# Rescheduling expert row gathering, selection transposes and output additions in the MoE phase

A Trainium2 kernel in raw Bass, reviewed for correctness before it was run.

## The reference

~~~python
import jax, jax.numpy as jnp
from jax import lax
import numpy as np
D_MODEL = 1024
BATCH = 1
SEQ = 256
DEPTH = 2
N_A_LAYERS = DEPTH // 2
N_B_LAYERS = DEPTH - N_A_LAYERS
N_DENSE = (DEPTH + 1) // 2
N_MOE = DEPTH // 2
D_RNN = D_MODEL
RNN_BLOCKS = 8
RNN_BLOCK_W = D_RNN // RNN_BLOCKS
CONV_W = 4
LRU_C = 8.0
HEAD_DIM = 64
N_Q_HEADS = D_MODEL // HEAD_DIM
N_KV_HEADS = 4
GROUP = N_Q_HEADS // N_KV_HEADS
WINDOW = 128
BLOCK = 128
ROPE_THETA = 10000.0
D_FF = 3 * D_MODEL
N_EXPERTS = 8
TOP_K = 2
D_FF_EXPERT = 7 * D_MODEL // 2
EPS = 1e-6
F32 = jnp.float32
kernel_name = "hybrid_rglru_yoco_swa_sink_moe"
def rms_norm(x, g):
    x32 = x.astype(F32)
    y = x32 * lax.rsqrt(jnp.mean(x32 * x32, axis=-1, keepdims=True) + EPS)
    return (y * g.astype(F32)).astype(x.dtype)
def modulate(x, g, shift, scale):
    return rms_norm(x, g) * (1 + scale[:, None, :]) + shift[:, None, :]
def rope_tables(positions, dtype):
    inv = ROPE_THETA ** (-jnp.arange(0, HEAD_DIM, 2, dtype=F32) / HEAD_DIM)
    ang = positions.astype(F32)[..., None] * inv
    return jnp.cos(ang)[:, :, None, :].astype(dtype), jnp.sin(ang)[:, :, None, :].astype(dtype)
def rotary(x, cos, sin):
    x1, x2 = jnp.split(x, 2, axis=-1)
    return jnp.concatenate([x1 * cos - x2 * sin, x2 * cos + x1 * sin], axis=-1)
def rglru_mixer(h, w_in, conv_w, conv_b, gx_w, gx_b, ga_w, ga_b, lam, w_out):
    bsz, seq, _ = h.shape
    xb, yb = jnp.split(h @ w_in, 2, axis=-1)
    xp = jnp.pad(xb, ((0, 0), (CONV_W - 1, 0), (0, 0)))
    xc = conv_b + xp[:, 0:seq] * conv_w[0]
    for k in range(1, CONV_W):
        xc = xc + xp[:, k:k + seq] * conv_w[k]
    xblk = xc.reshape(bsz, seq, RNN_BLOCKS, RNN_BLOCK_W)
    r_gate = jax.nn.sigmoid((jnp.einsum('bsnc,ncd->bsnd', xblk, ga_w).reshape(bsz, seq, D_RNN) + ga_b).astype(F32))
    i_gate = jax.nn.sigmoid((jnp.einsum('bsnc,ncd->bsnd', xblk, gx_w).reshape(bsz, seq, D_RNN) + gx_b).astype(F32))
    log_a = -LRU_C * r_gate * jax.nn.softplus(-lam.astype(F32))
    a = jnp.exp(log_a)
    b = jnp.sqrt(-jnp.expm1(2.0 * log_a)) * (i_gate * xc.astype(F32))
    def combine(left, right):
        a1, b1 = left
        a2, b2 = right
        return a1 * a2, a2 * b1 + b2
    _, hs = lax.associative_scan(combine, (a, b), axis=1)
    return (hs.astype(h.dtype) * jax.nn.gelu(yb)) @ w_out
def band_mask(nblk):
    n = jnp.arange(nblk)[:, None, None]
    i = jnp.arange(BLOCK)[None, :, None]
    j = jnp.arange(2 * BLOCK)[None, None, :]
    s = n * BLOCK - BLOCK + j
    d = n * BLOCK + i - s
    return (d >= 0) & (d < WINDOW) & (s >= 0)
def shared_kv(x, c_act, kv_norm, kv_ada_w, kv_ada_b, w_kv, k_norm, cos, sin):
    bsz, seq, _ = x.shape
    shift, scale = jnp.split(c_act @ kv_ada_w + kv_ada_b, 2, axis=-1)
    h = modulate(x, kv_norm, shift, scale)
    k, v = jnp.split(h @ w_kv, 2, axis=-1)
    k = k.reshape(bsz, seq, N_KV_HEADS, HEAD_DIM)
    v = v.reshape(bsz, seq, N_KV_HEADS, HEAD_DIM)
    k = rotary(rms_norm(k, k_norm), cos, sin)
    nblk = seq // BLOCK
    def to_windows(t):
        tb = t.reshape(bsz, nblk, BLOCK, N_KV_HEADS, HEAD_DIM).transpose(1, 0, 2, 3, 4)
        prev = jnp.concatenate([jnp.zeros_like(tb[:1]), tb[:-1]], axis=0)
        return jnp.concatenate([prev, tb], axis=2)
    return to_windows(k), to_windows(v)
def swa_sink_attention(h, w_q, q_norm, sinks, w_o, k_win, v_win, mask, cos, sin):
    bsz, seq, _ = h.shape
    nblk = seq // BLOCK
    q = (h @ w_q).reshape(bsz, seq, N_Q_HEADS, HEAD_DIM)
    q = rotary(rms_norm(q, q_norm), cos, sin)
    qb = q.reshape(bsz, nblk, BLOCK, N_KV_HEADS, GROUP, HEAD_DIM).transpose(1, 0, 2, 3, 4, 5)
    sink = sinks.astype(F32).reshape(N_KV_HEADS, GROUP)
    scale = HEAD_DIM ** -0.5
    def block_attn(args):
        qi, ki, vi, mi = args
        s = jnp.einsum('bqkgd,bskd->bkgqs', qi, ki).astype(F32) * scale
        s = jnp.where(mi[None, None, None], s, -jnp.inf)
        sink_col = jnp.broadcast_to(sink[None, :, :, None, None], s.shape[:-1] + (1,))
        p = jax.nn.softmax(jnp.concatenate([s, sink_col], axis=-1), axis=-1)[..., :-1]
        return jnp.einsum('bkgqs,bskd->bqkgd', p.astype(vi.dtype), vi)
    o = lax.map(block_attn, (qb, k_win, v_win, mask))
    o = o.transpose(1, 0, 2, 3, 4, 5).reshape(bsz, seq, N_Q_HEADS * HEAD_DIM)
    return o @ w_o
def swiglu(h, w_gu, w_down):
    g, u = jnp.split(h @ w_gu, 2, axis=-1)
    return (jax.nn.silu(g) * u) @ w_down
def moe_swiglu(h, w_router, w_gu, w_down):
    bsz, seq, d = h.shape
    t = h.reshape(-1, d)
    logits = (t @ w_router).astype(F32)
    top_v, top_i = lax.top_k(logits, TOP_K)
    top_w = jax.nn.softmax(top_v, axis=-1)
    gates = jnp.sum(jax.nn.one_hot(top_i, N_EXPERTS, dtype=F32) * top_w[..., None], axis=1)
    out = jnp.zeros_like(t)
    for e in range(N_EXPERTS):
        out = out + gates[:, e:e + 1].astype(t.dtype) * swiglu(t, w_gu[e], w_down[e])
    return out.reshape(bsz, seq, d)
def setup_inputs(seed: int = 0) -> dict:
    key = jax.random.key(seed)
    ks = iter(jax.random.split(key, 40))
    nrm = lambda shape, s: jax.random.normal(next(ks), shape, F32) * s
    gain = lambda shape: 1.0 + 0.05 * jax.random.normal(next(ks), shape, F32)
    D = D_MODEL
    x = nrm((BATCH, SEQ, D), 1.0)
    c = nrm((BATCH, D), 1.0)
    offs = jax.random.randint(next(ks), (BATCH, 1), 0, 1024, dtype=jnp.int32)
    positions = (offs + jnp.arange(SEQ, dtype=jnp.int32)[None, :]).astype(jnp.int32)
    ada_w = nrm((DEPTH, D, 6 * D), 0.1 * D ** -0.5)
    ada_b = nrm((DEPTH, 6 * D), 0.02)
    mix_norm = gain((DEPTH, D))
    ffn_norm = gain((DEPTH, D))
    a_w_in = nrm((N_A_LAYERS, D, 2 * D_RNN), D ** -0.5)
    a_conv_w = nrm((N_A_LAYERS, CONV_W, D_RNN), CONV_W ** -0.5)
    a_conv_b = nrm((N_A_LAYERS, D_RNN), 0.02)
    a_gx_w = nrm((N_A_LAYERS, RNN_BLOCKS, RNN_BLOCK_W, RNN_BLOCK_W), RNN_BLOCK_W ** -0.5)
    a_gx_b = nrm((N_A_LAYERS, D_RNN), 0.02)
    a_ga_w = nrm((N_A_LAYERS, RNN_BLOCKS, RNN_BLOCK_W, RNN_BLOCK_W), RNN_BLOCK_W ** -0.5)
    a_ga_b = nrm((N_A_LAYERS, D_RNN), 0.02)
    u = jax.random.uniform(next(ks), (N_A_LAYERS, D_RNN), F32, 0.9, 0.999)
    sig = u ** (1.0 / LRU_C)
    a_lambda = jnp.log(sig) - jnp.log1p(-sig)
    a_w_out = nrm((N_A_LAYERS, D_RNN, D), D_RNN ** -0.5)
    kv_norm = gain((D,))
    kv_ada_w = nrm((D, 2 * D), 0.1 * D ** -0.5)
    kv_ada_b = nrm((2 * D,), 0.02)
    w_kv = nrm((D, 2 * N_KV_HEADS * HEAD_DIM), D ** -0.5)
    k_norm = gain((HEAD_DIM,))
    b_w_q = nrm((N_B_LAYERS, D, N_Q_HEADS * HEAD_DIM), D ** -0.5)
    b_q_norm = gain((N_B_LAYERS, HEAD_DIM))
    b_sinks = nrm((N_B_LAYERS, N_Q_HEADS), 1.0)
    b_w_o = nrm((N_B_LAYERS, N_Q_HEADS * HEAD_DIM, D), (N_Q_HEADS * HEAD_DIM) ** -0.5)
    f_w_gu = nrm((N_DENSE, D, 2 * D_FF), D ** -0.5)
    f_w_down = nrm((N_DENSE, D_FF, D), D_FF ** -0.5)
    m_router = nrm((N_MOE, D, N_EXPERTS), D ** -0.5)
    m_w_gu = nrm((N_MOE, N_EXPERTS, D, 2 * D_FF_EXPERT), D ** -0.5)
    m_w_down = nrm((N_MOE, N_EXPERTS, D_FF_EXPERT, D), D_FF_EXPERT ** -0.5)
    return {"x": x, "c": c, "positions": positions, "ada_w": ada_w, "ada_b": ada_b,
            "mix_norm": mix_norm, "ffn_norm": ffn_norm, "a_w_in": a_w_in, "a_conv_w": a_conv_w,
            "a_conv_b": a_conv_b, "a_gx_w": a_gx_w, "a_gx_b": a_gx_b, "a_ga_w": a_ga_w,
            "a_ga_b": a_ga_b, "a_lambda": a_lambda, "a_w_out": a_w_out, "kv_norm": kv_norm,
            "kv_ada_w": kv_ada_w, "kv_ada_b": kv_ada_b, "w_kv": w_kv, "k_norm": k_norm,
            "b_w_q": b_w_q, "b_q_norm": b_q_norm, "b_sinks": b_sinks, "b_w_o": b_w_o,
            "f_w_gu": f_w_gu, "f_w_down": f_w_down, "m_router": m_router, "m_w_gu": m_w_gu,
            "m_w_down": m_w_down}
def reference(x, c, positions, ada_w, ada_b, mix_norm, ffn_norm, a_w_in, a_conv_w, a_conv_b,
              a_gx_w, a_gx_b, a_ga_w, a_ga_b, a_lambda, a_w_out, kv_norm, kv_ada_w, kv_ada_b,
              w_kv, k_norm, b_w_q, b_q_norm, b_sinks, b_w_o, f_w_gu, f_w_down, m_router,
              m_w_gu, m_w_down):
    cos, sin = rope_tables(positions, x.dtype)
    c_act = jax.nn.silu(c)
    mask = band_mask(x.shape[1] // BLOCK)
    k_win = None
    v_win = None
    for l in range(DEPTH):
        mod = c_act @ ada_w[l] + ada_b[l]
        sh1, sc1, g1, sh2, sc2, g2 = jnp.split(mod, 6, axis=-1)
        if l < N_A_LAYERS:
            h = modulate(x, mix_norm[l], sh1, sc1)
            y = rglru_mixer(h, a_w_in[l], a_conv_w[l], a_conv_b[l], a_gx_w[l], a_gx_b[l],
                            a_ga_w[l], a_ga_b[l], a_lambda[l], a_w_out[l])
        else:
            if l == N_A_LAYERS:
                k_win, v_win = shared_kv(x, c_act, kv_norm, kv_ada_w, kv_ada_b, w_kv, k_norm, cos, sin)
            bi = l - N_A_LAYERS
            h = modulate(x, mix_norm[l], sh1, sc1)
            y = swa_sink_attention(h, b_w_q[bi], b_q_norm[bi], b_sinks[bi], b_w_o[bi],
                                   k_win, v_win, mask, cos, sin)
        x = x + (1 + g1[:, None, :]) * y
        h = modulate(x, ffn_norm[l], sh2, sc2)
        if l % 2 == 0:
            y = swiglu(h, f_w_gu[l // 2], f_w_down[l // 2])
        else:
            y = moe_swiglu(h, m_router[l // 2], m_w_gu[l // 2], m_w_down[l // 2])
        x = x + (1 + g2[:, None, :]) * y
    return x
_drawn_inputs = setup_inputs
def setup_inputs(seed=0):
    import zlib
    import numpy as np
    out = dict(_drawn_inputs(seed))
    spreads = {}
    factors = {'a_gx_b': 4.029, 'a_ga_b': 19.016, 'b_sinks': 21.918, 'k_norm': 3.33, 'b_q_norm': 8.0}
    for name, (base, spread) in spreads.items():
        noise = np.random.default_rng([zlib.crc32(name.encode()), seed]).standard_normal(out[name].shape)
        drawn = base * np.exp(spread * noise) if base else spread * noise
        out[name] = __import__('jax').numpy.asarray(drawn.astype(out[name].dtype))
    for name, factor in factors.items():
        out[name] = (out[name] * factor).astype(out[name].dtype)
    return out
~~~

## The kernel before

This version passed the check below.

Parts that the change does not touch are left out, as marked.

~~~python
import math
from contextlib import ExitStack
import concourse.bass as bass
from concourse import mybir
F32 = mybir.dt.float32
I32 = mybir.dt.int32
F32R = mybir.dt.float32r
BF16 = mybir.dt.bfloat16
ALU = mybir.AluOpType
ACT = mybir.ActivationFunctionType
AX = mybir.AxisListType
P = 128
D = 1024
SEQ = 256
KC = D // P
NB = SEQ // P
D_FF = 3 * D
FE = 7 * D // 2
E = 8
HD = 64
NH = D // HD
NKV = 4
EPS = 1e-6
LRU_C = 8.0
CAP = 96
NBLK = -(-SEQ // CAP)
RING = 7
WB = 4
SLOT = 4096
UC = 512
PAIRS_DENSE = D_FF // (2 * P)
TB = 32
TBLKS = CAP // TB
SW = FE // 2
SUPERS = FE // SW
ROWS = SW // P
SEG = SW // 4
PER_SET = 8
UNITS = 3 * SUPERS * PER_SET
SLOTS = 18
JOB_SLOTS = 16
FIRST = 0
SORTED = E - 1
SLOT_RANK = (0, 3, 4, 1, 5, 6, 2)
FEW = 3
CAP_FEW = 64
BLOCKS = [TBLKS] + [2 if r < FEW else TBLKS for r in SLOT_RANK]
ROW_TURN = 3
ROW_PICK = 4
ADD_STEP = 3
NEG = -1e30
TWO_PI = (6.28125, 0.0019350051879882812, 3.019916050561733e-07)
class Signal:
    def __init__(self, sem):
        self.sem, self.n = sem, 0
    def up(self, ins):
        ins.then_inc(self.sem, 1)
        self.n += 1
def build(nc, x, c, positions, inv_freq, ada_w, ada_b, mix_norm, ffn_norm, a_w_in, a_conv_w, a_conv_b,
          a_gx_w, a_gx_b, a_ga_w, a_ga_b, a_lambda, a_w_out, kv_norm, kv_ada_w, kv_ada_b, w_kv,
          k_norm, b_w_q, b_q_norm, b_sinks, b_w_o, f_w_gu, f_w_down, m_router, m_w_gu, m_w_down, out):
    ctx = ExitStack()
    with ctx:
        def sb(name, shape, dt=F32):
            return ctx.enter_context(nc.sbuf_tensor(name, shape, dt))
        def sem(name):
            return ctx.enter_context(nc.semaphore(name))
        ring_all = sb("ring", [P, RING * SLOT])
        ring = [ring_all[:, i * SLOT:(i + 1) * SLOT] for i in range(RING)]
        xT = sb("xT", [P, KC, SEQ])
        A = sb("A", [P, KC, SEQ])
        cols = sb("cols", [P, 224])
        mod = sb("mod", [P, 112])
        aff = sb("aff", [P, 40])
        gate1 = sb("gate1", [P, 32])
        cact = sb("cact", [P, 8])
        lru = sb("lru", [P, 8, 8])
# ... lines 78 to 116 left out
        psum = ctx.enter_context(nc.psum_tensor("psum", [P, 8, 512], F32))
        bank = [psum[:, i, :] for i in range(8)]
        with ExitStack() as region:
            def shared(name, shape, dt=F32):
                return region.enter_context(nc.sbuf_tensor(name, shape, dt))
            H = shared("H", [P, KC, SEQ])
            G = shared("G", [P, KC, SEQ])
            B = shared("B", [P, KC, SEQ])
            C = shared("C", [P, KC, SEQ])
# ... lines 126 to 140 left out
        with ExitStack() as region:
# ... lines 142 to 149 left out
            ring_more = shared("ring_more", [P, 2 * SW])
            pick = shared("pick", [P, NB, E, CAP])
        ada_acc = lambda v: (sqb if v % 4 < 2 else qw)[:, v % 2, :]
        cpad = dup[:, 0:32 * KC].rearrange("p (k m) -> p k m", k=KC)
# ... lines 154 to 162 left out
        PT = flat(G)[:, 0:12 * P].rearrange("p (b n) -> p b n", b=4)
        htok = A[:, :, :].rearrange("p k n -> p (k n)").rearrange("p (b n) -> p b n", b=NB)
        xin = Dd[:, :, :].rearrange("p k n -> p (k n)").rearrange("p (b n) -> p b n", b=NB)
        rt_aff = H[:, 0, 0:KC * E].rearrange("p (k e) -> p k e", k=KC)
# ... lines 167 to 173 left out
        selg = rms[:, 0:NB * CAP].rearrange("p (b n) -> p b n", b=NB)
        selT = rstd[0:CAP, :]
        back = silu[:, :, :].rearrange("p b n -> p (b n)")
        square = lambda i: rt[:, 0:7, :, :].rearrange("p a b e -> p (a b e)")[
# ... lines 178 to 181 left out
        CA_BIAS, CA_MIX = 0, 112
        CB = P
        CB_FFN, CB_KVN, CB_CONVW, CB_CONVB, CB_GXB, CB_GAB, CB_LAM, CB_C = (
            CB, CB + 16, CB + 24, CB + 56, CB + 64, CB + 72, CB + 80, CB + 88)
        NB_ROWS = 96
# ... lines 187 to 272 left out
        rank_ready = sem("rank_ready")
        pick_ready = sem("pick_ready")
        xrow_tp = sem("xrow_tp")
        xrow_done = sem("xrow_done")
        out_set = sem("out_set")
        turn_mm = sem("turn_mm")
        turn_set = sem("turn_set")
        add_mm = sem("add_mm")
        added = sem("added")
        cpad_ready = sem("cpad_ready")
# ... lines 283 to 286 left out
        g2_done = sem("g2_done")
        rows_mm = sem("rows_mm")
        xe_scaled = sem("xe_scaled")
        y_moved = sem("y_moved")
        y_ready = sem("y_ready")
        y_plain = sem("y_plain")
        sel_ready = sem("sel_ready")
# ... lines 294 to 299 left out
        silu_ready = sem("silu_ready")
        hs_ready = sem("hs_ready")
        hT_ready = sem("hT_ready")
        back_mm = sem("back_mm")
# ... lines 304 to 307 left out
        def moe_part(gu, down, kind, t, c):
            if kind == "d":
                rows_of = down[SW * t:SW * t + SW, :].rearrange("(p i) n -> p (i n)", p=P)
                return rows_of[:, SW * c:SW * c + SW]
            c0 = SW * t + (FE if kind == "u" else 0)
            return gu[c * P:(c + 1) * P, c0:c0 + SW]
        def job_raw(slot):
            return ring_all[:, SW * slot:SW * slot + SW]
        def job_pair(gu, down, kind, t, c, i):
            at = SW * (i % JOB_SLOTS)
            dst = ring_all[:, at:at + 2 * SW]
            if kind == "d":
                rows_of = down[SW * t:SW * t + SW, :].rearrange("(p i) n -> p (i n)", p=P)
                return dst, rows_of[:, SW * c:SW * c + 2 * SW]
            c0 = SW * t + (FE if kind == "u" else 0)
            return (dst.rearrange("p (k n) -> p k n", k=2),
# ... lines 324 to 337 left out
        def unit(name, parts, used_by):
            name_of[name] = len(units)
            units.append(parts)
            last_use.append(used_by)
        def task_end(T):
            return acc_full[T % 2], ACC_FULL_AT[T]
        ACC_FULL_AT = {T: T // 2 + 1 for T in range(10)}
        ADA_IN_DENSE = 15
        ADA_ROWS = 4
        TURNED = range(10, 26)
# ... lines 348 to 351 left out
        def moe_order(experts):
            prev = None
            for e in range(experts):
                for t in range(SUPERS):
                    yield "g", e, t
                    yield "u", e, t
# ... lines 358 to 372 left out
        DSTEPS = len(dense_steps)
# ... lines 374 to 392 left out
        ADA_LATE = [v for v in range(10, 10 + ADA_IN_DENSE) if ada_turn_at_step.get(v, DSTEPS) >= DSTEPS]
# ... lines 394 to 456 left out
        ACC_FREE_AT = {T: T // 2 + 1 for T in range(6)}
# ... lines 458 to 499 left out
        CONSTS = 15 + SORTED
# ... lines 501 to 506 left out
        ROWS_ON_SP = 5
        block = ctx.enter_context(nc.Block())
        @block.sync
        def _(sp):
# ... lines 511 to 543 left out
            for p, (n, i) in enumerate(pieces):
                cols_of_i = slice(512 * i, 512 * i + 512)
                sp.wait_ge(added, len(pieces) * (E - 1) + p + 1)
                sp.dma_start(out[0][n * P:(n + 1) * P, cols_of_i], acc[:, n, cols_of_i]).then_inc(out_set, 16)
            sp.wait_ge(out_set, 16 * len(pieces))
            def job(j, e, blk=0):
                gu = m_w_gu[0][bass.ds(e, 1)].rearrange("o r n -> (o r) n")
# ... lines 551 to 567 left out
        def _(pool):
# ... lines 569 to 583 left out
            do(nc.gpsimd.memset(mask[:, :], 0.0))
            for i, (sign, op) in enumerate(((1, ALU.is_ge), (-1, ALU.is_gt), (1, ALU.is_ge))):
                m = mask[:, i * P:(i + 1) * P]
                do(nc.gpsimd.affine_select(out=m, in_=m, compare_op=op, fill=NEG, base=0,
# ... lines 588 to 594 left out
            for e in range(E):
                for n in range(NB):
                    nc.gpsimd.tensor_scalar(pick[:, n, e, :], iota[:, 0:CAP], listed[:, n, e:e + 1], None,
                                            ALU.is_equal).then_inc(pick_ready, 1)
        @block.scalar
        def _(act):
            step = Signal(act_step)
            def then(ins, signal=None):
                s = signal or step
                s.up(ins)
                act.wait_ge(s.sem, s.n)
# ... lines 606 to 701 left out
            def dense_hi(n):
                t, part = dense_steps[n]
                if part == 0 or (part == 4 and t % 2 == 0):
                    slot, at = full_at[name_of[("gu", t) if part == 0 else ("down", t // 2)]]
                    act.wait_ge(ring_full[slot], at)
# ... lines 707 to 714 left out
            for k in range(KC):
                act.wait_ge(fx_ready, k + 1)
                nc.scalar.activation(fh[:, k, :], A[:, k, :], ACT.Copy).then_inc(fh_ready, 1)
            for n, (t, part) in enumerate(dense_steps):
                if n >= WB:
                    dense_hi(n)
# ... lines 721 to 723 left out
                m = t - 1 if part < 4 else t
                if (part == 0 and t) or (m == PAIRS_DENSE - 1 and part == 4):
                    act.wait_ge(dense_used, dense_steps.index((m, 3)) + 1)
                    after(act, gl_ready, m)
                    for i in range(2):
                        nc.scalar.activation(silu[:, i, :], bank[i][:, 0:SEQ], ACT.Silu).then_inc(silu_done, 1)
                if (part == 1 and t) or (m == PAIRS_DENSE - 1 and part == 4):
                    act.wait_ge(hid_done, m + 1)
                    nc.scalar.activation(gh[:, m % 2, :, :], silu[:, :, :], ACT.Copy).then_inc(gh_ready, 1)
# ... lines 733 to 789 left out
            for p in range(NH // 2):
                if p + 1 < NH // 2:
                    exps(p + 1)
                if p == 1:
                    for at, v in enumerate((27, 26)):
                        act.wait_ge(late_mm, at + 1)
                        nc.scalar.activation(late_acc[:, v - 26, :], late_bank(v)[:, :], ACT.Copy).then_inc(late_done, 1)
# ... lines 797 to 813 left out
            for half in range(2):
                for n in range(NB):
                    then(nc.scalar.activation(htok[:, n, 512 * half:512 * half + 512], xrow_bank(n, half)[:, :],
                                              ACT.Identity, scale=row_rstd[:, n:n + 1]), ht)
            for n in range(NB):
# ... lines 819 to 823 left out
            def take(first):
                for i in range(2):
# ... lines 826 to 829 left out
                    ins.then_inc(xe_ready, 1)
            def scale_rows(e):
                act.wait_ge(rows_mm, e)
                for k in range(KC):
                    ins = nc.scalar.activation(xe[:, e % 2, k, 0:TB * BLOCKS[e]], picked(e, k), ACT.Identity,
                                               scale=aff[:, 32 + k:33 + k], bias=mod[:, 88 + k:89 + k])
                ins.then_inc(xe_scaled, 1)
            def copy_turned(e):
                n = TB * BLOCKS[e]
                act.wait_ge(turn_mm, e + 1)
                nc.scalar.activation(selT[0:n, :], bank[5][0:n, 0:SEQ], ACT.Copy).then_inc(turn_set, 1)
            def g2_bias():
                act.dma_start(g2row[:, :], ada_b[1][None, 5 * D:6 * D].to_broadcast([P, D])).then_inc(g2_bias_in, 16)
            def silu_few(q, g_end):
                act.wait_ge(unit_used, g_end)
                after(act, hs_ready, q)
                nc.scalar.activation(sg[:, 0:2, :], gate_banks[:, 0:2, 0:SEG], ACT.Silu).then_inc(silu_ready, 1)
            def silu_of(q, g_end):
                act.wait_ge(unit_used, g_end)
                after(act, hs_ready, q)
                nc.scalar.activation(sg[:, :, :], gate_banks[:, :, 0:SEG], ACT.Silu).then_inc(silu_ready, 1)
            def last_quarter(b, signal):
                return nc.scalar.activation(y[TB * b:TB * b + TB, 768:1024], y_banks[96:128, 256 * b:256 * b + 256],
                                            ACT.Copy).then_inc(signal, 1)
            def y_out(e):
                act.wait_ge(unit_used, used_up_to(moe_sets, "d", e, SUPERS - 1))
                after(act, add_mm, len(pieces) * e)
                if not three[e]:
                    nc.scalar.activation(y[0:CAP_FEW, 512:1024], y_banks[CAP_FEW:P, 0:512], ACT.Copy).then_inc(y_moved, 1)
                    return
                for b in range(TBLKS):
                    last_quarter(b, y_moved)
            take(1)
            g2_bias()
            for s, (kind, e, t) in enumerate(moe_sets):
                if kind != "g":
                    continue
                if t == SUPERS - 1 and e:
                    y_out(e - 1)
                (silu_of if three[e] else silu_few)(SUPERS * e + t, PER_SET * (s + 1))
                if t == SUPERS - 1:
                    copy_turned(e)
                    if e + 1 < E:
                        scale_rows(e + 1)
            y_out(E - 1)
            def job(j, e, blk=0):
                take(j * 2 + (3 - 2 * E))
                for s, (kind, _, t) in enumerate(job_sets):
                    if kind == "g":
                        silu_of(j * SUPERS + t, j * UNITS + PER_SET * (s + 1))
                act.wait_ge(unit_used, j * UNITS + UNITS)
                nc.scalar.activation(y[0:CAP, 0:768], y_banks[0:CAP, 0:768], ACT.Copy).then_inc(y_plain, 1)
                for b in range(TBLKS):
                    last_quarter(b, y_plain)
                act.wait_ge(selT_mm, j + (1 - E))
                nc.scalar.activation(selT, bank[7][0:CAP, 0:SEQ], ACT.Copy).then_inc(selT_ready, 1)
            act.wait_ge(cnt_ready, 1)
            more_jobs(act, job)
        @block.vector
        def _(dve):
            step = Signal(dve_step)
            v_ = nc.vector
            def then(ins, signal=None):
                s = signal or step
                s.up(ins)
                dve.wait_ge(s.sem, s.n)
            dve.wait_ge(par_tp, 1)
            then(v_.tensor_copy(cols[:, 0:P + NB_ROWS], bank[5][:, 0:P + NB_ROWS]), Signal(cols_ready))
            xs = Signal(x_new)
            for i in range(4):
                dve.wait_ge(x_tp, i + 1)
# ... lines 901 to 923 left out
            def ada(v):
# ... lines 925 to 929 left out
                if v == 3:
                    affine(0, 8, CA_MIX, mr)
                elif v == 5:
                    gate(0, 16)
                elif v == 9:
                    affine(8, 32, CB_FFN, mr)
                elif v == 11:
                    gate(1, 40)
                elif v == 15:
                    affine(16, 56, CB_KVN)
                elif v == 19:
                    affine(24, 72, CA_MIX + 8, mr)
                elif v == 21:
                    gate(2, 80)
                elif v == 25:
                    affine(32, 96, CB_FFN + 8, mr)
                    then(v_.tensor_tensor(rt_aff, rt_w[:, :, :], aff[:, 32:40][:, :, None].to_broadcast([P, KC, E]),
# ... lines 947 to 1058 left out
            for i in range(4):
# ... lines 1060 to 1064 left out
                for k in (2 * i, 2 * i + 1):
                    dve.wait_ge(fh_ready, k + 1)
                    v_.tensor_tensor(fl[:, k, :], A[:, k, :], fh[:, k, :].bitcast(F32), ALU.subtract).then_inc(fl_ready, 1)
            for n, (t, part) in enumerate(dense_steps):
                if n >= WB:
                    dense_lo(n)
                if n == DSTEPS // 2:
                    angles()
                m = t - 1 if part < 4 else t
                if (part == 0 and t) or (m == PAIRS_DENSE - 1 and part == 4):
                    for i in range(2):
                        dve.wait_ge(silu_done, 2 * m + i + 1)
                        ins = v_.tensor_tensor(silu[:, i, :], silu[:, i, :], bank[i][:, SEQ:2 * SEQ], ALU.mult)
                    ins.then_inc(hid_done, 1)
                if (part == 1 and t) or (m == PAIRS_DENSE - 1 and part == 4):
                    dve.wait_ge(gh_ready, m + 1)
                    v_.tensor_tensor(gl[:, m % 2, :, :], silu[:, :, :], gh[:, m % 2, :, :].bitcast(F32),
# ... lines 1082 to 1192 left out
            R = lambda i: rt[:, i, :, 0:E]
# ... lines 1194 to 1237 left out
            def product(q, u_end):
                dve.wait_ge(unit_used, u_end)
                dve.wait_ge(silu_ready, q + 1)
                after(dve, hT_ready, q)
                v_.tensor_tensor(hs[:, :, :], sg[:, :, :], up_banks[:, :, 0:SEG], ALU.mult).then_inc(hs_ready, 1)
            def product_few(q, u_end):
                dve.wait_ge(unit_used, u_end)
                dve.wait_ge(silu_ready, q + 1)
                after(dve, hT_ready, q)
                v_.tensor_tensor(hs[:, 0:2, :], sg[:, 0:2, :], up_banks[:, 0:2, 0:SEG], ALU.mult).then_inc(hs_ready, 1)
            def turn_hidden(t, q):
                dve.wait_ge(hs_ready, q + 1)
                for g in range(4):
                    for j in range(TBLKS):
# ... lines 1252 to 1255 left out
            def turn_few(t, q):
                dve.wait_ge(hs_ready, q + 1)
                for g in range(4):
                    for j in range(2):
# ... lines 1260 to 1300 left out
            def y_scale(e):
                dve.wait_ge(unit_used, used_up_to(moe_sets, "d", e, SUPERS - 1))
                after(dve, add_mm, len(pieces) * e)
                n, c = (CAP, 768) if three[e] else (CAP_FEW, 512)
                v_.tensor_tensor(y[0:n, 0:c], y_banks[0:n, 0:c], g2row[0:n, 0:c], ALU.mult).then_inc(y_ready, 1)
                dve.wait_ge(y_moved, y_moves[e + 1])
                v_.tensor_tensor(y[0:n, c:1024], y[0:n, c:1024], g2row[0:n, c:1024], ALU.mult).then_inc(y_ready, 1)
            def add_rows(e):
                if e == 0:
                    dve.wait_ge(xrow_done, 2 * NB)
                for p, (n, i) in enumerate(pieces):
                    dve.wait_ge(add_mm, len(pieces) * e + p + 1)
                    part = acc[:, n, 512 * i:512 * i + 512]
                    v_.scalar_tensor_tensor(out=part, in0=bank[3 + p][:, :], scalar=tg[:, n, e:e + 1], in1=part,
# ... lines 1315 to 1360 left out
        def _(pe):
# ... lines 1362 to 1369 left out
            keep_clock(bank[2][:, :], 5)
            pe.wait_ge(par_in, 16 * len(rows))
            transposed(bank[5][:, 0:P], pa_rows[:, :], ident[:, :])
            transposed(bank[5][:, P:P + NB_ROWS], pb_rows[0:NB_ROWS, :], ident[0:NB_ROWS, 0:NB_ROWS]).then_inc(par_tp, 1)
# ... lines 1374 to 1387 left out
            def acc_bank():
                T = tasks[0]
# ... lines 1390 to 1417 left out
            def ada_sums(v):
                pe.wait_ge(ada_done, v - 1)
                pe.wait_ge(ada_sum, ada_sum_at(v))
                for j in range(4):
                    last = mm(bank[2 + v % 2][32 * j:32 * j + 32, 0:P], ones[:, 0:32],
                              ada_acc(v)[:, j * P:(j + 1) * P], start=True, stop=True)
                last.then_inc(ada_rows, 1)
            def ada_turn(v):
# ... lines 1426 to 1450 left out
            def mix_in(T):
# ... lines 1452 to 1455 left out
                else:
                    for k in range(KC):
                        pe.wait_ge(h_done, k + 1)
                        for a in range(2):
                            last = in_products(T, k, a, start=k == 0 and a == 0, stop=k == KC - 1, skip_group_check=True)
                last.then_inc(xb_full, 1)
            def side_in(T, halves=range(2)):
# ... lines 1463 to 1468 left out
            def gates(k):
                w = arrived("gates")
                pe.wait_ge(conv_done, k + 1)
                if k >= 2:
                    pe.wait_ge(gate_free, k - 1)
                mm(gate_bank(k)[:, 0:SEQ], w[:, k * P:(k + 1) * P], C[:, k, :], start=True, stop=True)
                mm(gate_bank(k)[:, SEQ:2 * SEQ], w[:, 1024 + k * P:1024 + (k + 1) * P], C[:, k, :], start=True,
                   stop=True).then_inc(gate_full, 1)
            def mix_out(a, k):
                w = columns(("out", a // 4))
                i = a % 4
                return mm(out_half(a), w[:, k, i * P:(i + 1) * P], C[:, k, :], start=k == 0 and a % 2 == 0,
                          stop=k == KC - 1, skip_group_check=True)
            mix_in(0)
            mix_in(1)
# ... lines 1484 to 1518 left out
            def stationary_split(o, w, xs, start, stop):
                hi, lo = dhi[:, w[0], w[1]:w[1] + P], dlo[:, w[0], w[1]:w[1] + P]
                mm(o, hi, xs[0], start=start, stop=False, skip_group_check=True)
                mm(o, hi, xs[1], start=False, stop=False, skip_group_check=True)
                return mm(o, lo, xs[0], start=False, stop=stop, skip_group_check=True)
            for n, (t, part) in enumerate(dense_steps):
                if part == 0 and t:
                    pe.wait_ge(hid_done, t)
# ... lines 1527 to 1581 left out
            def scores(p):
# ... lines 1583 to 1586 left out
                for j in range(2):
                    lo = HD * j
                    mm(score_bank(j)[:, 0:P], B[lo:lo + HD, p, 0:P], kT[lo:lo + HD, g, 0:P], start=True, stop=True)
                for j in range(2):
                    lo = HD * j
                    last = mm(score_bank(j)[:, P:3 * P], B[lo:lo + HD, p, P:2 * P], kT[lo:lo + HD, g, :], start=True,
                              stop=True)
                last.then_inc(sc_mm, 1)
            def probs_T(p):
# ... lines 1596 to 1603 left out
            def values(p):
# ... lines 1605 to 1611 left out
                for j in range(2):
                    o = heads_bank[HD * j:HD * j + HD, :]
                    p_ = PT[:, 2 * (p % 2) + j, :]
                    mm(o[:, 0:P], v0, p_[:, 0:P], start=True, stop=True)
                    mm(o[:, P:2 * P], v0, p_[:, P:2 * P], start=True, stop=False)
                    last = mm(o[:, P:2 * P], v1, p_[:, 2 * P:3 * P], start=False, stop=True)
                last.then_inc(pv_mm, 1)
            def late_rows(v):
# ... lines 1620 to 1624 left out
            def o_products(k, blocks):
                pe.wait_ge(o_evac, k + 1)
                for a in blocks:
                    w = columns(("o", a // 4))
                    last = mm(o_half(a), w[:, k, (a % 4) * P:(a % 4 + 1) * P], A[:, k, :],
                              start=k == 0 and a % 2 == 0, stop=k == KC - 1, skip_group_check=True)
                    if k == KC - 1 and a % 2:
                        last.then_inc(o_full, 1)
# ... lines 1633 to 1693 left out
            for k in range(KC):
                for n in range(NB):
                    last = mm(bank[0][:, n * E:(n + 1) * E], xT[:, k, n * P:(n + 1) * P], rt_aff[:, k, :],
                              start=k == 0 and n == 0, stop=k == KC - 1, skip_group_check=True)
            last.then_inc(rt_mm, 1)
            keep_clock(bank[2][:, :], 8)
            pe.wait_ge(mask_ready, 1)
            mm(pos_bank[:, 0:E], before[:, :], mskb[:, 0:E], start=True, stop=True)
            mm(pos_bank[:, E:2 * E], before[:, :], mskb[:, E:2 * E], start=True, stop=False)
            mm(pos_bank[:, E:2 * E], ones_b[:, :], mskb[:, 0:E], start=False, stop=True)
            mm(pos_bank[:, 2 * E:3 * E], ones_b[:, :], mskb[:, 0:E], start=True, stop=False)
            mm(pos_bank[:, 2 * E:3 * E], ones_b[:, :], mskb[:, E:2 * E], start=False, stop=True).then_inc(pos_mm, 1)
            keep_clock(bank[2][:, :], 3)
            pe.wait_ge(ht_done, 4)
            def gather(g):
                pe.wait_ge(sel_ready, g + 1)
                for k in range(KC):
                    for n in range(NB):
                        last = mm(bank[6 + k // 4][:, (k % 4) * CAP:(k % 4 + 1) * CAP],
                                  htok[:, n, k * P:(k + 1) * P], sel[:, n, :], start=n == 0, stop=n == NB - 1)
                    if k % 4 == 3:
                        last.then_inc(xg_mm, 1)
            def g2_rows():
                pe.wait_ge(late_done, 2)
                for i in range(2):
                    last = mm(bank[6 + i][:, :], ones[:, :], late_acc[:, i, :], start=True, stop=True)
                last.then_inc(g2_mm, 1)
            def turn_pick(e):
                rows_of = TB * BLOCKS[e]
                pe.wait_ge(pick_ready, NB * E)
                for n in range(NB):
                    last = transposed(bank[5][0:rows_of, n * P:(n + 1) * P], pick[:, n, e, 0:rows_of], ident[:, :])
                last.then_inc(turn_mm, 1)
            def add_piece(e, p):
                rows_of, (n, i) = TB * BLOCKS[e], pieces[p]
                pe.wait_ge(y_ready, 2 * e + i + 1)
                mm(bank[3 + p][:, :], selT[0:rows_of, n * P:(n + 1) * P], y[0:rows_of, 512 * i:512 * i + 512],
                   start=True, stop=True).then_inc(add_mm, 1)
            def pick_rows(e, k):
                for n in range(NB):
                    ins = mm(picked(e, k), htok[:, n, k * P:(k + 1) * P], pick[:, n, e, 0:TB * BLOCKS[e]],
                             start=n == 0, stop=n == NB - 1)
                return ins
            def in_step(banks, b, k, w, few=False):
                first, last = k == 0, k == KC - 1
                block = lambda n: xe[:, b, k, TB * n:TB * n + TB]
                for seg in range(2 if few else TBLKS):
                    for g in range(4):
                        if few:
                            n, c0 = g % 2, SEG * (2 * (g // 2) + seg)
                        else:
                            n, c0 = (g, SEG * seg) if g < TBLKS else (seg, SEG * g)
                        ins = mm(banks[TB * g:TB * g + TB, seg, 0:SEG], block(n), w[:, c0:c0 + SEG], start=first,
                                 stop=last, skip_group_check=True)
                return ins
            def y_pieces(few):
                if few:
                    return [(g, 0, 512, g % 2, 512 * (g // 2)) for g in range(4)]
                return [*[(j, 0, 512, j, 0) for j in range(TBLKS)], *[(TBLKS, 256 * r, 256, r, 768) for r in range(2)],
                        *[(j, 512, 256, j, 512) for j in range(TBLKS)], (TBLKS, 512, 256, 2, 768)]
            def down_step(t, i, raw, few=False):
                begins, last = t == 0 and i == 0, t == SUPERS - 1 and i == ROWS - 1
                for g, o0, n, b, c0 in y_pieces(few):
                    q0 = (D * i + c0) // 256
                    whole = n == 256 or q0 // 7 == (q0 + 1) // 7
                    for part in range(1 if whole else 2):
                        size = n if whole else 256
                        at = D * i + c0 + 256 * part
                        ins = mm(y_banks[TB * g:TB * g + TB, o0 + 256 * part:o0 + 256 * part + size],
                                 hT[:, t % 2, i, TB * b:TB * b + TB], raw(at // SW)[:, at % SW:at % SW + size],
                                 start=begins and part == 0 and o0 in (0, 512), stop=last, skip_group_check=True)
                return ins
            gather(0)
            def arrive(n):
                pe.wait_ge(unit_full[n % SLOTS], unit_at(n))
            for s, (kind, e, t) in enumerate(moe_sets):
                q, n0, few = SUPERS * e + t, PER_SET * s, not three[e]
                if kind == "g":
                    after(pe, silu_ready, q)
                    if t == 0 and e == 0:
                        pe.wait_ge(counts_read, 1)
                        pe.wait_ge(xrow_done, 2 * NB)
                    elif t == 0:
                        pe.wait_ge(xe_scaled, e)
                elif kind == "u":
                    after(pe, hs_ready, q)
                    if e and t == 0:
                        pe.wait_ge(turn_set, e)
                    elif e and t == SUPERS - 1:
                        pe.wait_ge(added, len(pieces) * e)
                else:
                    pe.wait_ge(hT_ready, q + 1)
                    if q == 0:
                        pe.wait_ge(g2_done, 2)
                    elif t == 0:
                        pe.wait_ge(y_ready, 2 * e)
                        pe.wait_ge(added, len(pieces) * e)
                if kind == "d":
                    for i in range(ROWS):
                        for c in range(-(-4 * i // 7), (4 * i + 3) // 7 + 1):
                            arrive(n0 + c)
                        last = down_step(t, i, lambda c: moe_raw((n0 + c) % SLOTS), few)
                        if (4 * i + 4) // 7 > 4 * i // 7:
                            last.then_inc(unit_used, 1)
                        if t == 0 and i == ROW_TURN:
                            pe.wait_ge(hs_ready, q + 2)
                            turn_pick(e)
                        if t == 0 and e + 1 < E and ROW_PICK <= i < ROW_PICK + KC:
                            last = pick_rows(e + 1, i - ROW_PICK)
                            if i == ROW_PICK + KC - 1:
                                last.then_inc(rows_mm, 1)
                    continue
                for k in range(KC):
                    arrive(n0 + k)
                    if s == 0 and k % 4 == 0:
                        pe.wait_ge(xe_ready, 1 + k // 4)
                    banks = gate_banks if kind == "g" else up_banks
                    in_step(banks, e % 2, k, moe_raw((n0 + k) % SLOTS), few).then_inc(unit_used, 1)
                    if s == 2 and k == 4:
                        g2_rows()
                    if kind == "g" and t == SUPERS - 1 and e and 0 <= k - ADD_STEP < len(pieces):
                        add_piece(e - 1, k - ADD_STEP)
            def job(j, e, blk=0):
                def arrive(i):
                    if i % 2 == 0:
                        pe.wait_ge(unit_full[i % JOB_SLOTS], j * per_job + job_full(i % JOB_SLOTS, i))
                gather(j + (1 - E))
                for s, (kind, _, t) in enumerate(job_sets):
                    n0 = PER_SET * s
                    if kind == "g":
                        if t == 0:
                            pe.wait_ge(xe_ready, 2 * j + (4 - 2 * E))
                        pe.wait_ge(silu_ready, j * SUPERS + t)
                    elif kind == "u":
                        pe.wait_ge(hs_ready, j * SUPERS + t)
                    else:
                        pe.wait_ge(hT_ready, j * SUPERS + (t + 1))
                    if kind == "d":
                        for i in range(ROWS):
                            for c in range(-(-4 * i // 7), (4 * i + 3) // 7 + 1):
                                arrive(n0 + c)
                            last = down_step(t, i, lambda c: job_raw((n0 + c) % JOB_SLOTS))
                            if (4 * i + 4) // 7 > 4 * i // 7:
                                last.then_inc(unit_used, 1)
                        continue
                    for k in range(KC):
                        arrive(n0 + k)
                        banks = gate_banks if kind == "g" else up_banks
                        in_step(banks, 0, k, job_raw((n0 + k) % JOB_SLOTS)).then_inc(unit_used, 1)
                pe.wait_ge(y_plain, j * 4 + (4 - 4 * E))
                pe.wait_ge(selg_ready, j + (1 - E))
                for b in range(NB):
                    last = transposed(bank[7][0:CAP, b * P:(b + 1) * P], selg[:, b, :], ident[:, :])
                last.then_inc(selT_mm, 1)
                pe.wait_ge(selT_ready, j + (1 - E))
                for n in range(NB):
                    for i in range(2):
                        mm(bank[(2, 3, 6, 7)[2 * n + i]][:, :], selT[:, n * P:(n + 1) * P],
                           y[0:CAP, 512 * i:512 * i + 512], start=True, stop=True).then_inc(back_mm, 1)
            pe.wait_ge(turn_set, E)
            for p in range(len(pieces)):
                add_piece(E - 1, p)
            pe.wait_ge(added, len(pieces) * E)
            more_jobs(pe, job)
NAMES = ["x", "c", "positions", "inv_freq", "ada_w", "ada_b", "mix_norm", "ffn_norm", "a_w_in", "a_conv_w", "a_conv_b",
         "a_gx_w", "a_gx_b", "a_ga_w", "a_ga_b", "a_lambda", "a_w_out", "kv_norm", "kv_ada_w", "kv_ada_b", "w_kv",
         "k_norm", "b_w_q", "b_q_norm", "b_sinks", "b_w_o", "f_w_gu", "f_w_down", "m_router", "m_w_gu", "m_w_down"]
def kernel(**inputs):
    import numpy as np
    import concourse.bacc as bacc
    from concourse.bass_utils import run_bass_kernel_spmd
    inv = (np.float32(10000.0) ** (-np.arange(0, HD, 2, dtype=np.float32) / np.float32(HD))).astype(np.float32)
    nc = bacc.Bacc("TRN2", target_bir_lowering=False, num_devices=1)
    arrays, args = {}, []
    for name in NAMES:
        a = np.ascontiguousarray(inv[None, :] if name == "inv_freq" else inputs[name])
        arrays[f"in_{name}"] = a
        args.append(nc.dram_tensor(f"in_{name}", a.shape, mybir.dt.from_np(a.dtype), kind="ExternalInput").ap())
    args.append(nc.dram_tensor("out_0", (1, SEQ, D), F32, kind="ExternalOutput").ap())
    build(nc, *args)
    r = run_bass_kernel_spmd(nc, [arrays], core_ids=[0])
    return r.results[0]["out_0"]
~~~

## The change

The change moves the per-expert side work on the tensor engine to fewer, denser places. The transpose of an expert's selection matrix and the gathering of input rows for the expert two ahead now run together in row 4 of the second down set, and the four add-back products run as one group in the middle of the following gate set. The scalar engine copies the transposed selection and scales the gathered rows before it moves the expert output. The wait on `turn_set` moves to the point where the shared PSUM banks are next overwritten, and a new wait on `xe_scaled` is added there.

~~~diff
--- before.py
+++ after.py
@@ -44,11 +44,10 @@
 SLOT_RANK = (0, 3, 4, 1, 5, 6, 2)
 FEW = 3
 CAP_FEW = 64
 BLOCKS = [TBLKS] + [2 if r < FEW else TBLKS for r in SLOT_RANK]
-ROW_TURN = 3
 ROW_PICK = 4
-ADD_STEP = 3
+ADD_STEP = 4
 NEG = -1e30
 TWO_PI = (6.28125, 0.0019350051879882812, 3.019916050561733e-07)
 class Signal:
     def __init__(self, sem):
@@ -864,14 +863,16 @@
             for s, (kind, e, t) in enumerate(moe_sets):
                 if kind != "g":
                     continue
                 if t == SUPERS - 1 and e:
+                    copy_turned(e - 1)
+                    if e + 1 < E:
+                        scale_rows(e + 1)
                     y_out(e - 1)
                 (silu_of if three[e] else silu_few)(SUPERS * e + t, PER_SET * (s + 1))
-                if t == SUPERS - 1:
-                    copy_turned(e)
-                    if e + 1 < E:
-                        scale_rows(e + 1)
+                if t == SUPERS - 1 and e == 0:
+                    scale_rows(1)
+            copy_turned(E - 1)
             y_out(E - 1)
             def job(j, e, blk=0):
                 take(j * 2 + (3 - 2 * E))
                 for s, (kind, _, t) in enumerate(job_sets):
@@ -1723,18 +1724,25 @@
                 pe.wait_ge(pick_ready, NB * E)
                 for n in range(NB):
                     last = transposed(bank[5][0:rows_of, n * P:(n + 1) * P], pick[:, n, e, 0:rows_of], ident[:, :])
                 last.then_inc(turn_mm, 1)
-            def add_piece(e, p):
-                rows_of, (n, i) = TB * BLOCKS[e], pieces[p]
-                pe.wait_ge(y_ready, 2 * e + i + 1)
-                mm(bank[3 + p][:, :], selT[0:rows_of, n * P:(n + 1) * P], y[0:rows_of, 512 * i:512 * i + 512],
-                   start=True, stop=True).then_inc(add_mm, 1)
-            def pick_rows(e, k):
-                for n in range(NB):
-                    ins = mm(picked(e, k), htok[:, n, k * P:(k + 1) * P], pick[:, n, e, 0:TB * BLOCKS[e]],
-                             start=n == 0, stop=n == NB - 1)
-                return ins
+            def add_rows_of(e):
+                rows_of = TB * BLOCKS[e]
+                pe.wait_ge(turn_set, e + 1)
+                if e + 2 < E:
+                    pe.wait_ge(xe_scaled, e + 2)
+                for p, (n, i) in enumerate(pieces):
+                    if n == 0:
+                        pe.wait_ge(y_ready, 2 * e + i + 1)
+                    mm(bank[3 + p][:, :], selT[0:rows_of, n * P:(n + 1) * P], y[0:rows_of, 512 * i:512 * i + 512],
+                       start=True, stop=True).then_inc(add_mm, 1)
+            def pick_rows(e):
+                pe.wait_ge(pick_ready, NB * (e + 1))
+                for k in range(KC):
+                    for n in range(NB):
+                        last = mm(picked(e, k), htok[:, n, k * P:(k + 1) * P], pick[:, n, e, 0:TB * BLOCKS[e]],
+                                  start=n == 0, stop=n == NB - 1)
+                last.then_inc(rows_mm, 1)
             def in_step(banks, b, k, w, few=False):
                 first, last = k == 0, k == KC - 1
                 block = lambda n: xe[:, b, k, TB * n:TB * n + TB]
                 for seg in range(2 if few else TBLKS):
@@ -1776,11 +1784,9 @@
                     elif t == 0:
                         pe.wait_ge(xe_scaled, e)
                 elif kind == "u":
                     after(pe, hs_ready, q)
-                    if e and t == 0:
-                        pe.wait_ge(turn_set, e)
-                    elif e and t == SUPERS - 1:
+                    if e and t == SUPERS - 1:
                         pe.wait_ge(added, len(pieces) * e)
                 else:
                     pe.wait_ge(hT_ready, q + 1)
                     if q == 0:
@@ -1794,15 +1800,15 @@
                             arrive(n0 + c)
                         last = down_step(t, i, lambda c: moe_raw((n0 + c) % SLOTS), few)
                         if (4 * i + 4) // 7 > 4 * i // 7:
                             last.then_inc(unit_used, 1)
-                        if t == 0 and i == ROW_TURN:
-                            pe.wait_ge(hs_ready, q + 2)
-                            turn_pick(e)
-                        if t == 0 and e + 1 < E and ROW_PICK <= i < ROW_PICK + KC:
-                            last = pick_rows(e + 1, i - ROW_PICK)
-                            if i == ROW_PICK + KC - 1:
-                                last.then_inc(rows_mm, 1)
+                        if i == ROW_PICK and (t or e == 0):
+                            if q + 1 < SUPERS * E:
+                                pe.wait_ge(hs_ready, q + 2)
+                            if t:
+                                turn_pick(e)
+                            if e + t + 1 < E:
+                                pick_rows(e + t + 1)
                     continue
                 for k in range(KC):
                     arrive(n0 + k)
                     if s == 0 and k % 4 == 0:
@@ -1810,10 +1816,10 @@
                     banks = gate_banks if kind == "g" else up_banks
                     in_step(banks, e % 2, k, moe_raw((n0 + k) % SLOTS), few).then_inc(unit_used, 1)
                     if s == 2 and k == 4:
                         g2_rows()
-                    if kind == "g" and t == SUPERS - 1 and e and 0 <= k - ADD_STEP < len(pieces):
-                        add_piece(e - 1, k - ADD_STEP)
+                    if kind == "g" and t == SUPERS - 1 and e and k == ADD_STEP:
+                        add_rows_of(e - 1)
             def job(j, e, blk=0):
                 def arrive(i):
                     if i % 2 == 0:
                         pe.wait_ge(unit_full[i % JOB_SLOTS], j * per_job + job_full(i % JOB_SLOTS, i))
@@ -1849,11 +1855,9 @@
                 for n in range(NB):
                     for i in range(2):
                         mm(bank[(2, 3, 6, 7)[2 * n + i]][:, :], selT[:, n * P:(n + 1) * P],
                            y[0:CAP, 512 * i:512 * i + 512], start=True, stop=True).then_inc(back_mm, 1)
-            pe.wait_ge(turn_set, E)
-            for p in range(len(pieces)):
-                add_piece(E - 1, p)
+            add_rows_of(E - 1)
             pe.wait_ge(added, len(pieces) * E)
             more_jobs(pe, job)
 NAMES = ["x", "c", "positions", "inv_freq", "ada_w", "ada_b", "mix_norm", "ffn_norm", "a_w_in", "a_conv_w", "a_conv_b",
          "a_gx_w", "a_gx_b", "a_ga_w", "a_ga_b", "a_lambda", "a_w_out", "kv_norm", "kv_ada_w", "kv_ada_b", "w_kv",
~~~

## The check

The check is the build for the chip, then a run in the instruction-level simulator with its race detector on. The run must end, and the outputs must be finite and agree with the reference within bounds. The ways it can end:

A. it passes
B. a data race: two accesses to the same memory (SBUF, PSUM or DRAM) that nothing orders, a PSUM bank conflict among them
C. a semaphore race: a wait that different increments can meet, or an increment or clear that is not ordered with a wait and can change what the wait sees
D. deadlock or hang: instructions wait on each other for ever, whether the build finds the cycle, the simulator stops, or the run times out
E. NaN or inf turns up in an output or on the way
F. wrong values: finite, but they differ from the reference by more than the check allows
G. a read of memory that was never written or still holds another tile's data, or an access out of bounds
H. the build refuses the kernel: no space, an operand or instruction that the hardware rules do not allow, or a check of the builder such as low-precision accumulation
I. the chip stops the program with an error

## The review, before the run

Set order. SUPERS = 2 and ROWS = 14. `hs_ready, q + 2` inside `d` and `s == 2` for `g2_rows` imply g(e,0), u(e,0), d(e-1,1), g(e,1), u(e,1), d(e,0). The waits imply gate banks 0-2, up banks 3-5 and y banks 6-7. The definition of `picked` is not shown. The new `xe_scaled` wait before the writes to `bank[3 + p]` only makes sense if it lies in banks 3-4.

**Bank 5.** `turn_pick(e)` now runs in d(e,1), after u(e+1,0). With q = 2e+1 the wait is `hs_ready` 2e+3, which is the product for (e+1,0), so the up banks are drained. The reader is `copy_turned(e)`, on `turn_mm` e+1. The next writer is `add_rows_of(e)` in g(e+1,1), which waits `turn_set` e+1. The dropped `turn_set` wait in u(e,0) is not needed, because that transpose now follows u(e,0). For e = 7 there is no `hs_ready` wait, but d(7,1) already waited `hT_ready` 16, which follows the last product on the vector engine.

**Banks 3-4.** Picks run as d(0,0)→1, d(0,1)→2, …, d(5,1)→7. That is seven `rows_mm` increments, and `scale_rows(e)` waits for e. Pick 1 is drained before g(1,0) passes `xe_scaled` 1. Pick e+2 is drained before `add_rows_of(e)` passes `xe_scaled` e+2. In between, g(e+1,1) writes only the gate banks for k = 0..4. u(e+1,1) follows `added`.

**Bank 6.** Piece 3 shares it with y. Both orders of `pieces` meet n == 0 for each i before n == 1, so the thinned `y_ready` waits reach 2e+2 before piece 3. That value follows `y_moved`, so both engines have finished reading y. d(e+1,0) still waits `added`.

**xe.** `scale_rows(e+1)` writes the parity of expert e-1. Its `rows_mm` comes from d(e-1,1), after u(e-1,1), the last reader in tensor-engine order. g(e,1) reads the other parity at that time. Safe.

**selT and y.** `copy_turned(e-1)` waits `turn_mm` e. That transpose follows `add_rows_of(e-2)` on the tensor engine, so the old selT has been read. `y_out(e)` keeps its `add_mm` wait of 4e.

**pick.** `pick_rows(1)` waits `pick_ready` 4. GpSimd increments twice per expert in expert order, so this covers experts 0 and 1. `turn_pick` still waits for all 16.

**Deadlock.** At (g,e,1) the scalar engine needs `turn_mm` e and `rows_mm` e+1, both from row 4 of d(e-1,1). That row needs the product for (e,0), whose silu the scalar engine has already issued. Next, `y_out(e-1)` needs the end of d(e-1,1), which needs nothing later. At k = 4 of g(e,1) the tensor engine needs `turn_set` e, `xe_scaled` e+1 and `y_ready` 2e. All three precede silu(e,1) on the scalar engine. For e = 0, silu(0,1) comes before `scale_rows(1)`, matching `hs_ready` 2 in d(0,0). After the loop `copy_turned(7)` precedes `y_out(7)`, and `add_rows_of(7)` gets `turn_set` 8 and `y_ready` 16.

**Counts.** `turn_mm` and `turn_set` reach 8, `xe_scaled` 7, and `add_mm` and `added` 32. Each has one incrementing engine. `unit_used` is untouched, so ring reuse is unchanged.

**Numerics and shapes.** The same products use the same operands. The 64- and 96-row slices agree in `turn_pick`, `copy_turned` and `add_rows_of`. Pick groups open and close one at a time, and the open y accumulation lies in other banks, so start flags do not disturb it.

**Least trusted.** The vector engine's loop is not shown. d(e,1) now blocks at row 4 on the product for (e+1,0). If `y_scale(e)` preceded that product there, the two would wait on each other. Following set order, or the scalar engine's visible pattern, the product comes first. The bank of `picked` is the second such place: in gate banks it would race with g(e+1,1).

Chances: A 82%, B 7%, C 2%, D 5%, E 1%, F 1%, G 1%, H 1%, I 0%.

Forecast: A.

## The result

The version passed the check. It also gave the right result on a Trainium2 chip.

## An earlier try

An earlier version of this change failed with a data race:

~~~text
RaceCondition: Single-core race (core 0)
READ(pick) without proper synchronization with prior op WRITE(pick) which is Pool instruction #30, but this READ is only synchronized with Pool instructions through #27.
Prior Instruction I-2798 :  PL TensorScalarPtr out=[dt.float32@pick_set+96:[[1536, 128], [1, 96]]] in=[dt.float32@iota_set:[[288, 128], [1, 96]], dt.float32@rank_set+33:[[48, 128], [1, 1]]] op0=AluOpType.is_equal reverse0=False op1=AluOpType.bypass reverse1=False apply_transpose=False is_tensor_scalar_addr=False is_scalar_tensor_tensor=False is_tensor_tensor_scan=False negate_second_output=False  update:S[pick_ready]++1
Current Instruction I-9665 :  PE Matmult wait:S[hs_ready]>=2 out=[dt.float32@psum_set+1536:[[4096, 128], [1, 64]]] in=[dt.float32@pick_set+96:[[1536, 128], [1, 64]], dt.float32@A_set:[[2048, 128], [1, 128]]] start_tensor_calc=True stop_tensor_calc=False tile_size=(128, 128) tile_position=(0, 0) 
~~~

From that version to this one:

~~~diff
--- before.py
+++ after.py
@@ -1730,18 +1730,19 @@
                 pe.wait_ge(turn_set, e + 1)
                 if e + 2 < E:
                     pe.wait_ge(xe_scaled, e + 2)
                 for p, (n, i) in enumerate(pieces):
                     if n == 0:
                         pe.wait_ge(y_ready, 2 * e + i + 1)
                     mm(bank[3 + p][:, :], selT[0:rows_of, n * P:(n + 1) * P], y[0:rows_of, 512 * i:512 * i + 512],
                        start=True, stop=True).then_inc(add_mm, 1)
             def pick_rows(e):
+                pe.wait_ge(pick_ready, NB * (e + 1))
                 for k in range(KC):
                     for n in range(NB):
                         last = mm(picked(e, k), htok[:, n, k * P:(k + 1) * P], pick[:, n, e, 0:TB * BLOCKS[e]],
                                   start=n == 0, stop=n == NB - 1)
                 last.then_inc(rows_mm, 1)
             def in_step(banks, b, k, w, few=False):
                 first, last = k == 0, k == KC - 1
                 block = lambda n: xe[:, b, k, TB * n:TB * n + TB]
                 for seg in range(2 if few else TBLKS):
~~~

## Which parts matter

Each of these was run through the same check:

- the change without its part at lines 1780 to 1782 (from `if e and t == 0:`) of the kernel before: deadlocked ("DeadlockException: Deadlock detected! / simulate(): machine quiescent with 17 timeline(s) still parked — deadlock: /   core 0 I-15787: parked on SemWait { wait: SyncWait { sync_type: semaphore, id: 96, ant_name: Some("barrier_Pool_Activation_PE_DVE_SP_gather"), wait_mode: sem_ge_imm, wait_value: Some(4), wait_reg: None }, receive_overhead_ns: 8 }")

## Why

Two runs decide two places. The rest is read from code, and the passing run agrees with it.

**`pick`.** Before the change, `turn_pick(0)` ran at row 3 of d(0,0), and its `pe.wait_ge(pick_ready, NB * E)` also covered `pick_rows` from row 4 on. The change moves `turn_pick(0)` to d(0,1), while `pick_rows(1)` stays in d(0,0). The earlier try had no wait of its own there, and its race report shows it. The read at `pick_set+96` (n = 0, e = 1) carried only `hs_ready` >= 2 and was ordered through Pool #27, while the write was Pool #30.

This version adds `pe.wait_ge(pick_ready, NB * (e + 1))`. For e = 1 that is 4. GpSimd increments once per (e, n) in order of e, so 4 covers both halves of experts 0 and 1. The slip was to move a wait together with its first reader and leave a second reader behind.

**The dropped `turn_set` wait.** Removing `pe.wait_ge(turn_set, e)` from the up set was obligatory. With it kept, the run deadlocked.

In code order on the tensor engine, u(1,0) comes before d(0,1), and `turn_pick(0)` is now at row 4 of d(0,1). On the scalar engine, `copy_turned(0)` is in the g(1,1) turn and waits for `turn_mm` 1. So the tensor engine waits in u(1,0) for `turn_set` 1, the scalar engine waits for `turn_mm` 1, and that increment lies behind u(1,0). The printed message names only a barrier wait, so the cycle is derived from the code. The middle of `moe_order` is left out, but this order fits the run.

**Bank 5.** For e < 7, `turn_pick(e)` follows `pe.wait_ge(hs_ready, q + 2)`. In d(e,1) that means product (e+1,0) has drained the up banks. For e = 7 that wait is skipped, but d(7,1) starts behind `hT_ready` 16, and `turn_few` waits for the last product. The next write is piece 2 of `add_rows_of(e)`, behind `pe.wait_ge(turn_set, e + 1)`.

**Bank 3 and the picked rows.** The race report's output `psum_set+1536` is the start of bank 3, since 1536 = 3 × 512. `add_rows_of(e)` overwrites it with piece 0. `turn_set` does not protect it, because `copy_turned(e)` comes before `scale_rows(e+2)` on the scalar engine. `y_ready` 2e+1 does not either, because that increment does not wait for `y_moved`. `pe.wait_ge(xe_scaled, e + 2)` closes it. Without that wait, piece 0 could overwrite rows still being scaled (not run).

**Expert 0.** `scale_rows(1)` stays after silu(0,1). Its `rows_mm` 1 comes from d(0,0) after `hs_ready` 2, which needs that silu. Placed before it, as for e >= 1, the two engines would wait for each other (not run). For e >= 1, the `hs_ready` wait at row 4 of d(e-1,1) asks for product (e,0), whose silu was issued earlier.

**selT, xe and counts.** `copy_turned(e)` waits for `turn_mm` e+1, and that transpose follows `add_rows_of(e-1)` on the tensor engine. For e >= 1, `scale_rows(e+1)` writes the xe half last read in u(e-1,1), before the pick that raises `rows_mm` to e+1. Picks 1 to 7 give `rows_mm` 7, and eight transposes give `turn_mm` and `turn_set` 8.

Not settled: the full bank map of `picked`, the order of `pieces` and the vector engine's loop are left out. The pass and the chip result speak for them. No run removed the `xe_scaled` wait or the thinned `y_ready` waits one at a time.

## On a chip

The version also gave the right result on a Trainium2 chip, but the number of chip runs is not shown. The Trainium skill's page "PSUM — Partial Sum Buffer" says the hardware does not arbitrate two engines in one bank and quadrant, but raises an error and may return wrong data, so the semaphore order on banks 3 to 6 must hold at any chip timing. Whether the denser schedule is faster rests on nothing shown.

## The review in hindsight

The forecast was right. The deciding step was "`pick_rows(1)` waits `pick_ready` 4. GpSimd increments twice per expert in expert order, so this covers experts 0 and 1." That is the place where the earlier try raced. The separate check of expert 0's `scale_rows(1)` was also sound.

Two points were loose. The review called the old `turn_set` wait in u(e,0) "not needed", which is right but too weak. The run that kept it deadlocked, so its removal was necessary, and the review's own set order with the new place of `turn_pick` shows why.

It also said of `turn_set`, `xe_scaled` and `y_ready` that "All three precede silu(e,1) on the scalar engine." `y_ready` is raised by the vector engine in `y_scale`. Scalar order gives only the `y_moved` behind its second half. `y_scale(e-1)` must also come before product (e,1) on the vector engine. The review did name the vector engine's unseen loop as its least trusted place, though for a different pair.

Its other doubt, the bank of `picked`, is partly answered by the earlier try's report, which puts the first pick at the start of bank 3.

## What to carry to other kernels

When an instruction group moves later, list every wait inside it and ask which other readers lived on that wait. Each reader that now runs before the wait needs its own, with the count worked out, as `pick_rows` did here, unless another wait is shown to cover it. Then look for waits left at the old place: if the increment that such a wait needs now depends on work behind it on the same engine, keeping it is a deadlock, not extra safety. Before dropping it, check what orders the memory it used to protect, as `turn_set` in `add_rows_of` does for bank 5 here.
